# A change to a kernel

A Trainium2 kernel in Tile. Each change is traced through the code before it is run; then its result is given, and at the end why.

## The inputs

From the reference program:

~~~python
D_MODEL = 1024
BATCH = 1
SEQ = 512
DEPTH = 2
PLE_DIM = 256
HEAD_DIM = 128
GDN_HEADS = D_MODEL // 256
MOBA_HEADS = D_MODEL // 256
FOX_HEADS = D_MODEL // 128
GDN_W = GDN_HEADS * HEAD_DIM
MOBA_W = MOBA_HEADS * HEAD_DIM
FOX_W = FOX_HEADS * HEAD_DIM
MIX_W_AB = GDN_W + MOBA_W
MIX_W_C = FOX_W
CONV_K = 4
GDN_CHUNK = 64
MOBA_BLOCK = 256
MOBA_TOPK = 3
MOBA_QCHUNK = 16
FOX_QBLOCK = 128
IN_AB = 3 * GDN_W + 2 * GDN_HEADS + 3 * MOBA_W + MIX_W_AB
IN_C = 3 * FOX_W + FOX_HEADS + MIX_W_C
N_EVEN = (DEPTH + 1) // 2
N_ODD = DEPTH // 2
RMS_EPS = 1e-6
NEG = -1e30
F32 = jnp.float32
kernel_name = 'hybrid_gdn_moba_fox'
_drawn_inputs = setup_inputs
def setup_inputs(seed: int = 0) -> dict:
    key = jax.random.key(seed)
    ks = jax.random.split(key, 18)
    nrm = jax.random.normal
    dt = jnp.exp(jax.random.uniform(ks[6], (N_EVEN, GDN_HEADS), F32, np.log(1e-3), np.log(1e-1)))
    return {
        'x': nrm(ks[0], (BATCH, SEQ, D_MODEL), F32),
        'p': nrm(ks[1], (DEPTH, BATCH, SEQ, PLE_DIM), F32),
        'norm_g': 1.0 + 0.02 * nrm(ks[2], (DEPTH, D_MODEL), F32),
        'w_in_ab': nrm(ks[3], (N_EVEN, D_MODEL, IN_AB), F32) * D_MODEL ** -0.5,
        'conv_w': nrm(ks[4], (N_EVEN, CONV_K, 3 * GDN_W), F32) * CONV_K ** -0.5,
        'a_log': jnp.log(jax.random.uniform(ks[5], (N_EVEN, GDN_HEADS), F32, 1.0, 16.0)),
        'dt_bias': dt + jnp.log(-jnp.expm1(-dt)),
        'gdn_norm_g': 1.0 + 0.02 * nrm(ks[7], (N_EVEN, HEAD_DIM), F32),
        'w_out_ab': nrm(ks[8], (N_EVEN, MIX_W_AB, D_MODEL), F32) * MIX_W_AB ** -0.5,
        'w_in_c': nrm(ks[9], (N_ODD, D_MODEL, IN_C), F32) * D_MODEL ** -0.5,
        'forget_b': jax.random.uniform(ks[10], (N_ODD, FOX_HEADS), F32, 1.0, 5.0),
        'w_out_c': nrm(ks[11], (N_ODD, MIX_W_C, D_MODEL), F32) * MIX_W_C ** -0.5,
        'ple_norm_g': 1.0 + 0.02 * nrm(ks[12], (DEPTH, D_MODEL), F32),
        'w_ple_gate': nrm(ks[13], (DEPTH, D_MODEL, D_MODEL), F32) * D_MODEL ** -0.5,
        'w_ple_proj': nrm(ks[14], (DEPTH, PLE_DIM, D_MODEL), F32) * PLE_DIM ** -0.5,
        'final_g': 1.0 + 0.02 * nrm(ks[15], (D_MODEL,), F32),
    }
def setup_inputs(seed=0):
    import zlib
    import numpy as np
    out = dict(_drawn_inputs(seed))
    spreads = {}
    factors = {'norm_g': 4.312, 'gdn_norm_g': 8.0, 'ple_norm_g': 8.0, 'final_g': 2.86}
    for name, (base, spread) in spreads.items():
        noise = np.random.default_rng([zlib.crc32(name.encode()), seed]).standard_normal(out[name].shape)
        drawn = base * np.exp(spread * noise) if base else spread * noise
        out[name] = __import__('jax').numpy.asarray(drawn.astype(out[name].dtype))
    for name, factor in factors.items():
        out[name] = (out[name] * factor).astype(out[name].dtype)
    return out
~~~

## The kernel

This version passes the check below.

~~~python
import math
from contextlib import ExitStack
import concourse.bass as bass
import concourse.tile as tile
from concourse import mybir
from concourse.masks import make_identity
from concourse._compat import with_exitstack
F32 = mybir.dt.float32
F32R = mybir.dt.float32r
BF16 = mybir.dt.bfloat16
AF = mybir.ActivationFunctionType
ALU = mybir.AluOpType
AX = mybir.AxisListType
P = 128
S = 512
D = 1024
KT = D // P
NT = S // P
HD = 128
GH = 4
MH = 4
FH = 8
EPS = 1e-6
NEG = -1e30
SCALE = HD ** -0.5
@with_exitstack
def kernel_body(
    ctx: ExitStack, tc: tile.TileContext,
    x, p, norm_g, w_in_ab, conv_w, a_log, dt_bias, gdn_norm_g, w_out_ab,
    w_in_c, forget_b, w_out_c, ple_norm_g, w_ple_gate, w_ple_proj, final_g, out, dbg=None,
):
    nc = tc.nc
    V, A, G, T = nc.vector, nc.scalar, nc.gpsimd, nc.tensor
    const = ctx.enter_context(tc.tile_pool(name="const", bufs=1))
    wp = ctx.enter_context(tc.tile_pool(name="wp", bufs=1))
    gp = ctx.enter_context(tc.tile_pool(name="gp", bufs=1))
    sm = ctx.enter_context(tc.tile_pool(name="sm", bufs=1))
    dram = ctx.enter_context(tc.tile_pool(name="dram", bufs=1, space=bass.MemoryType.DRAM))
    psA = ctx.enter_context(tc.tile_pool(name="psA", bufs=4, space=bass.MemoryType.PSUM))
    psB = ctx.enter_context(tc.tile_pool(name="psB", bufs=4, space=bass.MemoryType.PSUM))
    uid = [0]
    def nm(s):
        uid[0] += 1
        return f"{s}_{uid[0]}"
    def t2(s, dt=F32, shape=(P, S)):
        return gp.tile(list(shape), dt, name=nm(s), tag="t2", bufs=66)
    def t4(s, dt=F32, shape=(P, 1024)):
        return gp.tile(list(shape), dt, name=nm(s), tag="t4", bufs=4)
    def mmps(s, shape=(P, S)):
        return psA.tile(list(shape), F32, name=nm(s), tag="mm")
    def auxps(s, shape=(P, S)):
        return psB.tile(list(shape), F32, name=nm(s), tag="aux")
    def small(s, shape, dt=F32):
        n = nm(s)
        return sm.tile(list(shape), dt, name=n, tag=n)
    def smallr(s, shape, bufs=3):
        return sm.tile(list(shape), F32, name=nm(s), tag=s, bufs=bufs)
    def dump(name, ap):
        if dbg and name in dbg:
            nc.sync.dma_start(dbg[name], ap)
    ident = const.tile([P, P], F32, name="ident")
    make_identity(nc, ident)
    identb = const.tile([P, P], BF16, name="identb")
    V.tensor_copy(identb, ident)
    ones = const.tile([P, P], F32, name="ones")
    G.memset(ones, 1.0)
    zero = const.tile([P, P], F32, name="zero")
    G.memset(zero, 0.0)
    cmask = const.tile([P, P], F32, name="cmask")
    G.affine_select(out=cmask, in_=zero, pattern=[[-1, P]], compare_op=ALU.is_ge, fill=NEG,
                    base=0, channel_multiplier=1)
    cmaskb = const.tile([P, P], BF16, name="cmaskb")
    V.tensor_copy(cmaskb, cmask)
    gmask = const.tile([P, P], F32, name="gmask")
    G.affine_select(out=gmask, in_=zero, pattern=[[1, P]], compare_op=ALU.is_ge, fill=NEG,
                    base=0, channel_multiplier=-1)
    G.memset(gmask[0:64, 64:128], NEG)
    offm = const.tile([P, P], F32, name="offm")
    G.memset(offm, 0.0)
    G.memset(offm[32:64, 0:32], 1.0)
    G.memset(offm[96:128, 64:96], 1.0)
    reset = const.tile([P, S], F32, name="reset")
    G.memset(reset, 1.0)
    G.memset(reset.rearrange("p (c i) -> p c i", i=64)[:, :, 0:1], 0.0)
    xr = {}
    for hf in range(2):
        for t in range(NT):
            xr[t, hf] = t2("xr")
            nc.sync.dma_start(xr[t, hf], x[0, t * P:(t + 1) * P, hf * 512:(hf + 1) * 512])
    NV = 81
    vrow = small("vrow", [NV, P])
    nc.sync.dma_start(vrow[0:16], norm_g.rearrange("i (f q) -> (i f) q", q=P))
    nc.sync.dma_start(vrow[16:32], ple_norm_g.rearrange("i (f q) -> (i f) q", q=P))
    nc.sync.dma_start(vrow[32:33], gdn_norm_g)
    nc.sync.dma_start(vrow[33:81], conv_w[0].rearrange("k (f q) -> (k f) q", q=P))
    gate_raw = {}
    for nme, w, c0 in (("ab", w_in_ab[0], 1536), ("f", w_in_c[0], 3072)):
        gate_raw[nme] = small("graw", [P, KT, 8])
        nc.sync.dma_start(gate_raw[nme], w[:, c0:c0 + 8].rearrange("(k q) c -> q k c", q=P))
    alog = small("alog", [32, 1])
    G.memset(alog, 0.0)
    nc.sync.dma_start(alog[0:4], a_log.rearrange("o h -> h o"))
    gbias = small("gbias", [P, 1])
    G.memset(gbias, 0.0)
    nc.sync.dma_start(gbias[0:4], dt_bias.rearrange("o h -> h o"))
    gsgn = small("gsgn", [P, 1])
    G.memset(gsgn, 1.0)
    G.memset(gsgn[64:128], -1.0)
    fbias = small("fbias", [32, 1])
    G.memset(fbias, 0.0)
    nc.sync.dma_start(fbias[0:8], forget_b.rearrange("o h -> h o"))
    vps = auxps("vps", (P, P))
    T.transpose(vps[:, 0:NV], vrow, ident[0:NV, 0:NV])
    vec = small("vec", [P, NV])
    V.tensor_copy(vec, vps[:, 0:NV])
    ng = lambda i, f: vec[:, i * 8 + f:i * 8 + f + 1]
    pg = lambda i, f: vec[:, 16 + i * 8 + f:16 + i * 8 + f + 1]
    gdng = vec[:, 32:33]
    cw = lambda k, f: vec[:, 33 + k * 12 + f:33 + k * 12 + f + 1]
    def split_act(src, scale, hi, lo):
        A.activation(hi, src, AF.Copy, scale=scale)
        V.scalar_tensor_tensor(out=lo, in0=src, scalar=scale, in1=hi.bitcast(F32),
                               op0=ALU.mult, op1=ALU.subtract)
    def wload(view, a, c):
        raw = wp.tile([P, a, c], F32, name=nm("raw"), tag="raw", bufs=2)
        nc.sync.dma_start(raw, view)
        return raw
    def wsplit(raw, a, c):
        hi = wp.tile([P, a, c], F32R, name=nm("whi"), tag="whi", bufs=3)
        lo = wp.tile([P, a, c], F32R, name=nm("wlo"), tag="wlo", bufs=3)
        A.activation(hi, raw, AF.Copy)
        G.tensor_tensor(out=lo, in0=raw, in1=hi.bitcast(F32), op=ALU.subtract)
        return hi, lo
    def wpair(w, c0):
        raw = wload(w[:, c0:c0 + 256].rearrange("(k q) c -> q k c", q=P), KT, 256)
        return [wsplit(raw[:, :, j * P:(j + 1) * P], KT, P) for j in range(2)]
    def unitT(w2, h):
        hi, lo = w2
        ps = mmps("u")
        for k in range(KT):
            hh, hl = h[k]
            T.matmul(ps, lhsT=hi[:, k, :], rhs=hh, start=(k == 0), stop=False)
            T.matmul(ps, lhsT=hi[:, k, :], rhs=hl, start=False, stop=False)
            T.matmul(ps, lhsT=lo[:, k, :], rhs=hh, start=False, stop=(k == KT - 1))
        return ps
    def rowsV(w, c0, h):
        pss = [mmps("vr") for _ in range(NT)]
        for kc in range(2):
            raw = wload(w[kc * 512:(kc + 1) * 512, c0:c0 + 512].rearrange("(k q) c -> q k c", q=P), 4, 512)
            for k2 in range(2):
                hi, lo = wsplit(raw[:, 2 * k2:2 * k2 + 2, :], 2, 512)
                for t in range(NT):
                    for j in range(2):
                        k = kc * 4 + k2 * 2 + j
                        hh, hl = (a[:, t * P:(t + 1) * P] for a in h[k])
                        T.matmul(pss[t], lhsT=hh, rhs=hi[:, j, :], start=(k == 0), stop=False)
                        T.matmul(pss[t], lhsT=hl, rhs=hi[:, j, :], start=False, stop=False)
                        T.matmul(pss[t], lhsT=hh, rhs=lo[:, j, :], start=False, stop=(k == KT - 1))
        return pss
    def newh(xs, gain):
        h = []
        for f in range(KT):
            hi, lo = t2("hhi", F32R), t2("hlo", F32R)
            split_act(xs[f], gain(f), hi, lo)
            h.append((hi, lo))
        return h
    def sumsq(xs):
        acc = None
        for f in range(KT):
            sq = t2("sq")
            A.activation(sq, xs[f], AF.Square)
            if acc is None:
                acc = sq
            else:
                G.tensor_add(sq, sq, acc)
                acc = sq
        return acc
    def rstd_of(dst, src, scale):
        V.tensor_scalar(out=dst, in0=src, scalar1=scale, scalar2=EPS, op0=ALU.mult, op1=ALU.add)
        A.activation(dst, dst, AF.Ln)
        A.activation(dst, dst, AF.Exp, scale=-0.5)
    def rstd_bc(xs):
        acc = sumsq(xs)
        ps = auxps("ssps")
        T.matmul(ps, lhsT=ones, rhs=acc, start=True, stop=True)
        r = t2("rstd")
        rstd_of(r, ps, 1.0 / D)
        return r
    def rstd_rows(r):
        ps = auxps("rrps", (P, NT, P))
        for t in range(NT):
            T.transpose(ps[:, t, :], r[:, t * P:(t + 1) * P], ident)
        rr = small("rrow", [P, NT])
        V.tensor_copy(rr, ps[:, :, 0])
        return rr
    def gate_unit(name, cols, h):
        st = t4("gst", F32R, (P, KT, P))
        V.tensor_copy(st, zero[:, None, :].to_broadcast([P, KT, P]))
        raw = gate_raw[name]
        for r0, c0, n in cols:
            A.activation(st[:, :, r0:r0 + n], raw[:, :, c0:c0 + n], AF.Copy)
            V.tensor_tensor(out=st[:, :, r0 + 32:r0 + 32 + n], in0=raw[:, :, c0:c0 + n],
                            in1=st[:, :, r0:r0 + n].bitcast(F32), op=ALU.subtract)
        ps = mmps("gate")
        for k in range(KT):
            T.matmul(ps, lhsT=st[:, k, :], rhs=h[k][0], start=(k == 0), stop=False)
            T.matmul(ps, lhsT=st[:, k, :], rhs=h[k][1], start=False, stop=(k == KT - 1))
        return ps
    def softplus(y, R):
        ab = t2("spa")
        A.activation(ab[R], y[R], AF.Abs)
        A.activation(ab[R], ab[R], AF.Exp, scale=-1.0)
        V.tensor_scalar(out=ab[R], in0=ab[R], scalar1=1.0, scalar2=None, op0=ALU.add)
        A.activation(ab[R], ab[R], AF.Ln)
        V.scalar_tensor_tensor(out=y[R], in0=y[R], scalar=0.0, in1=ab[R], op0=ALU.max, op1=ALU.add)
    def attention(qT, kT, vh, bias):
        mx, nmx, sums = smallr("mx", [P, NT]), smallr("nmx", [P, NT]), smallr("sums", [P, NT])
        pr = []
        for i in range(NT):
            n = (i + 1) * P
            ps = auxps("S")
            T.matmul(ps[:, 0:n], lhsT=qT[:, i * P:(i + 1) * P], rhs=kT[:, 0:n], start=True, stop=False)
            T.matmul(ps[:, i * P:n], lhsT=identb, rhs=cmaskb, start=False, stop=True)
            pt = t2("P")
            V.tensor_tensor_reduce(out=pt[:, 0:n], in0=ps[:, 0:n], in1=bias[:, 0:n], scale=1.0, scalar=0.0,
                                   op0=ALU.add, op1=ALU.max, accum_out=mx[:, i:i + 1])
            V.tensor_scalar(out=nmx[:, i:i + 1], in0=mx[:, i:i + 1], scalar1=-1.0, scalar2=None, op0=ALU.mult)
            A.activation(pt[:, 0:n], pt[:, 0:n], AF.Exp, bias=nmx[:, i:i + 1], accum_out=sums[:, i:i + 1])
            pr.append(pt)
        rs = smallr("rs", [P, NT])
        V.reciprocal(rs, sums)
        for i in range(NT):
            n = (i + 1) * P
            V.tensor_scalar(out=pr[i][:, 0:n], in0=pr[i][:, 0:n], scalar1=rs[:, i:i + 1], scalar2=None,
                            op0=ALU.mult)
        pts = []
        for j in range(NT):
            ps = auxps("PTp")
            for i in range(j, NT):
                T.transpose(ps[:, i * P:(i + 1) * P], pr[i][:, j * P:(j + 1) * P], ident)
            pt = t2("PT")
            A.activation(pt[:, j * P:S], ps[:, j * P:S], AF.Copy)
            pts.append(pt)
        ps = auxps("O")
        for j in range(NT):
            T.matmul(ps[:, j * P:S], lhsT=vh(j), rhs=pts[j][:, j * P:S], start=(j == 0), stop=(j == NT - 1))
        return ps
    def gated(oT, zps, rstd):
        zt = t2("z")
        V.tensor_tensor(out=zt, in0=zps, in1=rstd, op=ALU.mult)
        A.activation(zt, zt, AF.Silu)
        V.tensor_tensor(out=zt, in0=zt, in1=oT, op=ALU.mult)
        hi, lo = t2("yhi", F32R), t2("ylo", F32R)
        A.activation(hi, zt, AF.Copy)
        V.tensor_tensor(out=lo, in0=zt, in1=hi.bitcast(F32), op=ALU.subtract)
        return hi, lo
    def load_pT(i):
        rows = []
        for t in range(NT):
            r = smallr("prow", [P, 256], bufs=4)
            nc.sync.dma_start(r, p[i, 0, t * P:(t + 1) * P, :])
            rows.append(r)
        res = []
        for k in range(2):
            ps = auxps("pT")
            for t in range(NT):
                T.transpose(ps[:, t * P:(t + 1) * P], rows[t][:, k * P:(k + 1) * P], ident)
            hi, lo = t2("phi", F32R), t2("plo", F32R)
            A.activation(hi, ps, AF.Copy)
            V.tensor_tensor(out=lo, in0=ps, in1=hi.bitcast(F32), op=ALU.subtract)
            res.append((hi, lo))
        return res
    def ple_weights(i):
        res = []
        for c in range(2):
            raw = wp.tile([P, 2, 512], F32, name=nm("pw"), tag="raw", bufs=2)
            nc.sync.dma_start(raw, w_ple_proj[i, :, c * 512:(c + 1) * 512].rearrange("(k q) c -> q k c", q=P))
            hi, lo = [], []
            for k in range(2):
                a, b = t2("pwhi", F32R), t2("pwlo", F32R)
                A.activation(a, raw[:, k], AF.Copy)
                G.tensor_tensor(out=b, in0=raw[:, k], in1=a.bitcast(F32), op=ALU.subtract)
                hi.append(a)
                lo.append(b)
            res.append((hi, lo))
        return res
    xT = []
    h = []
    for f in range(KT):
        ps = auxps("xT")
        for t in range(NT):
            T.transpose(ps[:, t * P:(t + 1) * P], xr[t, f // 4][:, (f % 4) * P:(f % 4 + 1) * P], ident)
        xt = t2("x0")
        V.tensor_copy(xt, ps)
        xT.append(xt)
        hi, lo = t2("hhi", F32R), t2("hlo", F32R)
        split_act(xt, ng(0, f), hi, lo)
        h.append((hi, lo))
    rstd = rstd_bc(xT)
    gps = gate_unit("ab", [(0, 0, 4), (64, 4, 4)], h)
    gb = t2("gb")
    G.memset(gb, 0.0)
    tl = t2("tl")
    y = t2("gy")
    for r0 in (0, 64):
        A.activation(tl[r0:r0 + 32], gps[r0 + 32:r0 + 64], AF.Copy)
        V.tensor_tensor(out=y[r0:r0 + 32], in0=gps[r0:r0 + 32], in1=tl[r0:r0 + 32], op=ALU.add)
        V.tensor_tensor(out=y[r0:r0 + 32], in0=y[r0:r0 + 32], in1=rstd[r0:r0 + 32], op=ALU.mult)
        R = slice(r0, r0 + 32)
        V.tensor_scalar(out=y[R], in0=y[R], scalar1=gsgn[R], scalar2=gbias[R], op0=ALU.mult, op1=ALU.add)
        softplus(y, R)
    nea = small("nea", [32, 1])
    A.activation(nea, alog, AF.Exp)
    V.tensor_scalar(out=nea, in0=nea, scalar1=-1.0, scalar2=None, op0=ALU.mult)
    V.tensor_scalar(out=y[0:32], in0=y[0:32], scalar1=nea, scalar2=None, op0=ALU.mult)
    V.tensor_tensor_scan(out=gb[0:32], data0=reset[0:32], data1=y[0:32], initial=0.0, op0=ALU.mult, op1=ALU.add)
    A.activation(gb[64:96], y[64:96], AF.Exp, scale=-1.0)
    dump("gb", gb)
    ps = auxps("gbT", (P, NT, P))
    for t in range(NT):
        T.transpose(ps[:, t, :], gb[:, t * P:(t + 1) * P], ident)
    Gp, bp = small("Gp", [P, GH, NT]), small("bp", [P, GH, NT])
    V.tensor_copy(Gp, ps[:, :, 0:4].rearrange("p t h -> p h t"))
    V.tensor_copy(bp, ps[:, :, 64:68].rearrange("p t h -> p h t"))
    gd = dram.tile([GH, S], F32, name="gd")
    nc.gpsimd.dma_start(gd, gb[0:4])
    Gb = []
    for hh in range(GH):
        b = t2("Gb")
        nc.gpsimd.dma_start(b, gd[hh:hh + 1, :].to_broadcast([P, S]))
        Gb.append(b)
    GL = small("GL", [P, GH, NT])
    decay, EG = [], []
    for hh in range(GH):
        for c in range(2):
            V.tensor_copy(GL[c * 64:(c + 1) * 64, hh, :],
                          Gb[hh].rearrange("p (t i) -> p t i", i=P)[c * 64:(c + 1) * 64, :, c * 64 + 63])
        d = t2("decay")
        for t in range(NT):
            V.scalar_tensor_tensor(out=d[:, t * P:(t + 1) * P], in0=Gb[hh][:, t * P:(t + 1) * P],
                                   scalar=Gp[:, hh, t:t + 1], in1=gmask, op0=ALU.subtract, op1=ALU.add)
        A.activation(d, d, AF.Exp)
        decay.append(d)
        A.activation(Gb[hh], Gb[hh], AF.Exp)
        EG.append(Gb[hh])
    eGL = small("eGL", [P, GH, 8])
    for hh in range(GH):
        V.tensor_copy(eGL[:, hh, :], EG[hh].rearrange("p (c i) -> p c i", i=64)[:, :, 63])
    eGp, eGLG = small("eGp", [P, GH, NT]), small("eGLG", [P, GH, NT])
    A.activation(eGp, Gp, AF.Exp)
    V.tensor_tensor(out=GL, in0=GL, in1=Gp, op=ALU.subtract)
    A.activation(eGLG, GL, AF.Exp)
    qkv = [None] * 12
    for f0 in (4, 0, 8, 6, 2, 10):
        ws = wpair(w_in_ab[0], f0 * P)
        for j in range(2):
            f = f0 + j
            ps = unitT(ws[j], h)
            u = t2("cu")
            V.tensor_tensor(out=u, in0=ps, in1=rstd, op=ALU.mult)
            acc = t2("cacc")
            V.tensor_scalar(out=acc, in0=u, scalar1=cw(3, f), scalar2=None, op0=ALU.mult)
            for tap in range(3):
                o = 3 - tap
                V.scalar_tensor_tensor(out=acc[:, o:], in0=u[:, 0:S - o], scalar=cw(tap, f), in1=acc[:, o:],
                                       op0=ALU.mult, op1=ALU.add)
            A.activation(acc, acc, AF.Silu)
            qkv[f] = acc
    qT, kT, vT = qkv[0:4], qkv[4:8], qkv[8:12]
    dump("q0", qT[0]); dump("k0", kT[0]); dump("v0", vT[0])
    ssq, ssk = small("ssq", [P, GH, NT]), small("ssk", [P, GH, NT])
    krow, vrow_ = [], []
    for hh in range(GH):
        for src, dst, keep in ((qT, ssq, None), (kT, ssk, krow), (vT, None, vrow_)):
            ps = auxps("tr", (P, NT, P))
            for t in range(NT):
                T.transpose(ps[:, t, :], src[hh][:, t * P:(t + 1) * P], ident)
            if dst is not None:
                sq = t2("sqr", shape=(P, NT, P))
                A.activation(sq, ps, AF.Square)
                V.tensor_reduce(out=dst[:, hh, :], in_=sq, axis=AX.X, op=ALU.add)
            if keep is not None:
                r = t2("row", shape=(P, NT, P))
                V.tensor_copy(r, ps)
                keep.append(r)
    bR2, nbR2, Rinv = small("bR2", [P, GH, NT]), small("nbR2", [P, GH, NT]), small("Rinv", [P, GH, NT])
    V.tensor_scalar(out=ssk, in0=ssk, scalar1=EPS, scalar2=None, op0=ALU.add)
    V.reciprocal(bR2, ssk)
    V.tensor_tensor(out=bR2, in0=bR2, in1=bp, op=ALU.mult)
    V.tensor_scalar(out=nbR2, in0=bR2, scalar1=-1.0, scalar2=None, op0=ALU.mult)
    A.activation(Rinv, ssk, AF.Ln)
    A.activation(Rinv, Rinv, AF.Exp, scale=0.5)
    oeps = small("oeps", [P, GH, NT])
    V.tensor_scalar(out=oeps, in0=ssq, scalar1=EPS, scalar2=EPS * HD, op0=ALU.add, op1=ALU.mult)
    b3 = lambda a, hh: a[:, hh, :].unsqueeze(2).to_broadcast([P, NT, P])
    qk, kn = [], []
    kd = dram.tile([4, GH, NT, 32, 32], F32, name="kd")
    for hh in range(GH):
        a, b = t2("qk"), t2("kn")
        for t in range(NT):
            c = slice(t * P, (t + 1) * P)
            ps = auxps("kk", (P, 2, P))
            T.matmul(ps[:, 0, :], lhsT=kT[hh][:, c], rhs=kT[hh][:, c], start=True, stop=True)
            T.matmul(ps[:, 1, :], lhsT=kT[hh][:, c], rhs=qT[hh][:, c], start=True, stop=True)
            V.scalar_tensor_tensor(out=b[:, c], in0=ps[:, 0, :], scalar=bR2[:, hh, t:t + 1], in1=decay[hh][:, c],
                                   op0=ALU.mult, op1=ALU.mult)
            V.tensor_tensor(out=a[:, c], in0=ps[:, 1, :], in1=decay[hh][:, c], op=ALU.mult)
        qk.append(a)
        kn.append(b)
        for bl in range(4):
            nc.gpsimd.dma_start(kd[bl, hh].rearrange("t r c -> r t c"),
                                b.rearrange("p (t i) -> p t i", i=P)[bl * 32:(bl + 1) * 32, :, bl * 32:(bl + 1) * 32])
    NB = 64
    ub = t4("ub", shape=(NB, 32, 32))
    nc.gpsimd.dma_start(ub, kd.rearrange("b h t r c -> (b h t) r c"))
    vb = t4("vb", shape=(NB, 32, 32))
    V.tensor_copy(vb, zero[0:NB, 0:32].unsqueeze(1).to_broadcast([NB, 32, 32]))
    V.tensor_copy(vb.rearrange("p a b -> p (a b)")[:, 0:1024:33], ones[0:NB, 0:32])
    tmp = t4("tmpb", shape=(NB, 32, 32))
    for j in range(31, 0, -1):
        n = 32 - j
        tv = tmp.rearrange("p a b -> p (a b)")[:, 0:j * n].rearrange("p (a b) -> p a b", b=n)
        V.tensor_tensor(out=tv, in0=ub[:, 0:j, j:j + 1].to_broadcast([NB, j, n]),
                        in1=vb[:, j:j + 1, j:32].to_broadcast([NB, j, n]), op=ALU.mult)
        V.tensor_tensor(out=vb[:, 0:j, j:32], in0=vb[:, 0:j, j:32], in1=tv, op=ALU.subtract)
    vbT = t4("vbT", shape=(NB, 32, 32))
    V.tensor_copy(vbT, vb.rearrange("p a b -> p b a"))
    xd = dram.tile([2, 4, GH, NT, 32, 32], F32, name="xd")
    nc.gpsimd.dma_start(xd[0].rearrange("b h t r c -> (b h t) r c"), vb)
    nc.gpsimd.dma_start(xd[1].rearrange("b h t r c -> (b h t) r c"), vbT)
    zT = []
    for hh in range(GH):
        bdT, bd = t2("bdT", shape=(P, NT, P)), t2("bd", shape=(P, NT, P))
        for k, dst in ((0, bdT), (1, bd)):
            G.memset(dst, 0.0)
            for bl in range(4):
                nc.gpsimd.dma_start(dst[bl * 32:(bl + 1) * 32, :, bl * 32:(bl + 1) * 32],
                                    xd[k, bl, hh].rearrange("t r c -> r t c"))
        ps = auxps("t1", (P, NT, P))
        for t in range(NT):
            T.matmul(ps[:, t, :], lhsT=kn[hh][:, t * P:(t + 1) * P], rhs=bd[:, t, :], start=True, stop=True)
        t1 = t2("t1", shape=(P, NT, P))
        V.tensor_tensor(out=t1, in0=ps, in1=offm.unsqueeze(1).to_broadcast([P, NT, P]), op=ALU.mult)
        ps = auxps("t2", (P, NT, P))
        for t in range(NT):
            T.matmul(ps[:, t, :], lhsT=t1[:, t, :], rhs=bdT[:, t, :], start=True, stop=True)
        V.tensor_tensor(out=bdT, in0=bdT, in1=ps, op=ALU.subtract)
        zT.append(bdT)
    dump("zT0", zT[0].rearrange("p a b -> p (a b)"))
    us, wqs, kds = [], [], []
    for hh in range(GH):
        vr, kr = vrow_[hh], krow[hh]
        V.tensor_tensor(out=vr, in0=vr, in1=b3(Rinv, hh), op=ALU.mult)
        ek, kdc = t2("ek", shape=(P, NT, P)), t2("kdc", shape=(P, NT, P))
        V.tensor_tensor(out=ek, in0=kr, in1=b3(eGp, hh), op=ALU.mult)
        V.tensor_tensor(out=kdc, in0=kr, in1=b3(eGLG, hh), op=ALU.mult)
        ps = auxps("u", (P, NT, P))
        for t in range(NT):
            T.matmul(ps[:, t, :], lhsT=zT[hh][:, t, :], rhs=vr[:, t, :], start=True, stop=True)
        u = t2("u", shape=(P, NT, P))
        V.tensor_tensor(out=u, in0=ps, in1=b3(bR2, hh), op=ALU.mult)
        ps = auxps("w", (P, NT, P))
        for t in range(NT):
            T.matmul(ps[:, t, :], lhsT=ek[:, t, :], rhs=zT[hh][:, t, :], start=True, stop=True)
        wq = t4("wq", shape=(P, NT, 4, 64))
        V.tensor_tensor(out=wq[:, :, 1:3, :], in0=qT[hh].rearrange("p (t c i) -> p t c i", c=2, i=64),
                        in1=EG[hh].rearrange("p (t c i) -> p t c i", c=2, i=64), op=ALU.mult)
        A.activation(wq[:, :, 0, :], ps[:, :, 0:64], AF.Copy)
        A.activation(wq[:, :, 3, :], ps[:, :, 64:128], AF.Copy)
        us.append(u)
        wqs.append(wq)
        kds.append(kdc)
    dump("u0", us[0].rearrange("p a b -> p (a b)"))
    oTa = [t2("oTa") for _ in range(GH)]
    st = None
    for t in range(NT):
        vn = t2("vn", shape=(P, GH, P))
        o1 = t2("o1", shape=(P, GH, P))
        for c in range(2):
            n = 2 * t + c
            R = slice(c * 64, (c + 1) * 64)
            Ro = slice((1 - c) * 64, (2 - c) * 64)
            if st is not None:
                ps = auxps("ws", (P, GH, P))
                for hh in range(GH):
                    T.matmul(ps[:, hh, :], lhsT=wqs[hh][:, t, 2 * c:2 * c + 2, :], rhs=st[:, hh, :],
                             start=True, stop=True)
                A.activation(o1[R], ps[Ro], AF.Copy)
                for hh in range(GH):
                    V.scalar_tensor_tensor(out=vn[R, hh, :], in0=ps[R, hh, :], scalar=nbR2[R, hh, t:t + 1],
                                           in1=us[hh][R, t, :], op0=ALU.mult, op1=ALU.add)
            else:
                for hh in range(GH):
                    V.tensor_copy(vn[R, hh, :], us[hh][R, t, :])
                G.memset(o1[R], 0.0)
            if n < 7:
                ps = auxps("su", (P, GH, P))
                for hh in range(GH):
                    T.matmul(ps[:, hh, :], lhsT=kds[hh][R, t, :], rhs=vn[R, hh, :], start=True, stop=True)
                st2 = t2("st", shape=(P, GH, P))
                if st is None:
                    A.activation(st2, ps, AF.Copy)
                else:
                    for hh in range(GH):
                        V.scalar_tensor_tensor(out=st2[:, hh, :], in0=st[:, hh, :], scalar=eGL[:, hh, n:n + 1],
                                               in1=ps[:, hh, :], op0=ALU.mult, op1=ALU.add)
                st = st2
        ps = auxps("oi", (P, GH, P))
        for hh in range(GH):
            T.matmul(ps[:, hh, :], lhsT=qk[hh][:, t * P:(t + 1) * P], rhs=vn[:, hh, :], start=True, stop=True)
        V.tensor_tensor(out=o1, in0=ps, in1=o1, op=ALU.add)
        sq = t2("osq", shape=(P, GH, P))
        A.activation(sq, o1, AF.Square)
        r = smallr("ors", [P, GH])
        V.tensor_reduce(out=r, in_=sq, axis=AX.X, op=ALU.add)
        V.scalar_tensor_tensor(out=r, in0=r, scalar=1.0 / HD, in1=oeps[:, :, t], op0=ALU.mult, op1=ALU.add)
        A.activation(r, r, AF.Ln)
        A.activation(r, r, AF.Exp, scale=-0.5)
        V.tensor_tensor(out=o1, in0=o1, in1=r.unsqueeze(2).to_broadcast([P, GH, P]), op=ALU.mult)
        ps = auxps("oT", (P, GH, P))
        for hh in range(GH):
            T.transpose(ps[:, hh, :], o1[:, hh, :], ident)
            V.tensor_scalar(out=oTa[hh][:, t * P:(t + 1) * P], in0=ps[:, hh, :], scalar1=gdng, scalar2=None,
                            op0=ALU.mult)
    dump("oT0", oTa[0])
    rstds = t2("rstds")
    V.tensor_scalar(out=rstds, in0=rstd, scalar1=SCALE, scalar2=None, op0=ALU.mult)
    rrow = rstd_rows(rstd)
    B0 = 1544
    vrows = []
    for t, ps in enumerate(rowsV(w_in_ab[0], B0 + 1024, h)):
        vt = t2("vb")
        A.activation(vt, ps, AF.Copy, scale=rrow[:, t:t + 1])
        vrows.append(vt)
    iot = small("iot", [P, S])
    G.iota(iot, pattern=[[1, S]], base=0, channel_multiplier=0, allow_small_or_imprecise_dtypes=True)
    oTb = []
    for h0 in (0, 2):
        wq_ = wpair(w_in_ab[0], B0 + h0 * P)
        wk_ = wpair(w_in_ab[0], B0 + 512 + h0 * P)
        for j in range(2):
            hh = h0 + j
            q, k = t2("qb"), t2("kb")
            V.tensor_tensor(out=q, in0=unitT(wq_[j], h), in1=rstds, op=ALU.mult)
            V.tensor_tensor(out=k, in0=unitT(wk_[j], h), in1=rstd, op=ALU.mult)
            bias = t2("bias")
            G.tensor_scalar(out=bias, in0=iot, scalar1=2.0 ** (-8.0 * (hh + 1) / MH), scalar2=None, op0=ALU.mult)
            ps = attention(q, k, lambda i: vrows[i][:, hh * P:(hh + 1) * P], bias)
            o = t2("oTb")
            A.activation(o, ps, AF.Copy)
            oTb.append(o)
    dump("oT4", oTb[0])
    def mix_out(w_in, z0, w_out, oT, h, rstd, xT):
        y = []
        for f0 in range(0, KT, 2):
            ws = wpair(w_in, z0 + f0 * P)
            for j in range(2):
                y.append(gated(oT[f0 + j], unitT(ws[j], h), rstd))
        res = []
        for f0 in range(0, KT, 2):
            ws = wpair(w_out, f0 * P)
            for j in range(2):
                ps = unitT(ws[j], y)
                xn = t2("x1")
                V.tensor_tensor(out=xn, in0=ps, in1=xT[f0 + j], op=ALU.add)
                res.append(xn)
        return res
    pT = load_pT(0)
    pw = ple_weights(0)
    x1 = mix_out(w_in_ab[0], 3080, w_out_ab[0], oTa + oTb, h, rstd, xT)
    dump("x1", x1[0])
    h = newh(x1, lambda f: pg(0, f))
    rstd = rstd_bc(x1)
    xT = []
    for f0 in range(0, KT, 2):
        ws = wpair(w_ple_gate[0], f0 * P)
        for j in range(2):
            f = f0 + j
            pp = auxps("pp")
            whi, wlo = pw[f // 4]
            c = slice((f % 4) * P, (f % 4 + 1) * P)
            for k in range(2):
                T.matmul(pp, lhsT=whi[k][:, c], rhs=pT[k][0], start=(k == 0), stop=False)
                T.matmul(pp, lhsT=whi[k][:, c], rhs=pT[k][1], start=False, stop=False)
                T.matmul(pp, lhsT=wlo[k][:, c], rhs=pT[k][0], start=False, stop=(k == 1))
            ps = unitT(ws[j], h)
            gt = t2("gt")
            V.tensor_tensor(out=gt, in0=ps, in1=rstd, op=ALU.mult)
            A.activation(gt, gt, AF.Sigmoid)
            V.tensor_tensor(out=gt, in0=gt, in1=pp, op=ALU.mult)
            G.tensor_add(x1[f], x1[f], gt)
            xT.append(x1[f])
    dump("x2", xT[0])
    h = newh(xT, lambda f: ng(1, f))
    rstd = rstd_bc(xT)
    fps = gate_unit("f", [(0, 0, 8)], h)
    R = slice(0, 32)
    tl, y, cs = t2("ftl"), t2("fy"), t2("fcs")
    A.activation(tl[R], fps[32:64], AF.Copy)
    V.tensor_tensor(out=y[R], in0=fps[R], in1=tl[R], op=ALU.add)
    V.tensor_tensor(out=y[R], in0=y[R], in1=rstd[R], op=ALU.mult)
    V.tensor_scalar(out=y[R], in0=y[R], scalar1=fbias, scalar2=-1.0, op0=ALU.add, op1=ALU.mult)
    softplus(y, R)
    G.memset(tl[R], 1.0)
    V.tensor_tensor_scan(out=cs[R], data0=tl[R], data1=y[R], initial=0.0, op0=ALU.mult, op1=ALU.add)
    cd = dram.tile([FH, S], F32, name="cd")
    nc.gpsimd.dma_start(cd, cs[0:8])
    rstds = t2("rstds")
    V.tensor_scalar(out=rstds, in0=rstd, scalar1=SCALE, scalar2=None, op0=ALU.mult)
    rrow = rstd_rows(rstd)
    vrows = []
    for half in range(2):
        vs = []
        for t, ps in enumerate(rowsV(w_in_c[0], 2048 + half * 512, h)):
            vt = t2("vc")
            A.activation(vt, ps, AF.Copy, scale=rrow[:, t:t + 1])
            vs.append(vt)
        vrows.append(vs)
    oTc = []
    for h0 in range(0, FH, 2):
        wq_ = wpair(w_in_c[0], h0 * P)
        wk_ = wpair(w_in_c[0], 1024 + h0 * P)
        for j in range(2):
            hh = h0 + j
            q, k = t2("qc"), t2("kc")
            V.tensor_tensor(out=q, in0=unitT(wq_[j], h), in1=rstds, op=ALU.mult)
            V.tensor_tensor(out=k, in0=unitT(wk_[j], h), in1=rstd, op=ALU.mult)
            bias = t2("biasc")
            nc.gpsimd.dma_start(bias, cd[hh:hh + 1, :].to_broadcast([P, S]))
            ps = attention(q, k, lambda i: vrows[hh // 4][i][:, (hh % 4) * P:(hh % 4 + 1) * P], bias)
            o = t2("oTc")
            A.activation(o, ps, AF.Copy)
            oTc.append(o)
    pT = load_pT(1)
    pw = ple_weights(1)
    fg = small("fg", [P, D])
    nc.sync.dma_start(fg, final_g.unsqueeze(0).to_broadcast([P, D]))
    x3 = mix_out(w_in_c[0], 3080, w_out_c[0], oTc, h, rstd, xT)
    dump("x3", x3[0])
    h = newh(x3, lambda f: pg(1, f))
    rstd = rstd_bc(x3)
    rrow = rstd_rows(rstd)
    ppr = []
    for t in range(NT):
        tt = slice(t * P, (t + 1) * P)
        pr = t4("ppr")
        for c in range(2):
            pp = auxps("pp")
            whi, wlo = pw[c]
            for k in range(2):
                T.matmul(pp, lhsT=pT[k][0][:, tt], rhs=whi[k], start=(k == 0), stop=False)
                T.matmul(pp, lhsT=pT[k][1][:, tt], rhs=whi[k], start=False, stop=False)
                T.matmul(pp, lhsT=pT[k][0][:, tt], rhs=wlo[k], start=False, stop=(k == 1))
            V.tensor_copy(pr[:, c * 512:(c + 1) * 512], pp)
        ppr.append(pr)
    gw = {}
    for c in range(2):
        for kc in range(2):
            raw = wload(w_ple_gate[1, kc * 512:(kc + 1) * 512, c * 512:(c + 1) * 512]
                        .rearrange("(k q) c -> q k c", q=P), 4, 512)
            for k in range(4):
                hi, lo = t2("gwhi", F32R), t2("gwlo", F32R)
                A.activation(hi, raw[:, k], AF.Copy)
                G.tensor_tensor(out=lo, in0=raw[:, k], in1=hi.bitcast(F32), op=ALU.subtract)
                gw[kc * 4 + k, c] = (hi, lo)
    for t in range(NT):
        tt = slice(t * P, (t + 1) * P)
        xo = []
        ss = smallr("fss", [P, 2])
        for c in range(2):
            xps = auxps("x3r")
            for f in range(4):
                T.transpose(xps[:, f * P:(f + 1) * P], x3[c * 4 + f][:, tt], ident)
            ps = mmps("fg")
            for k in range(KT):
                hh, hl = h[k]
                hi, lo = gw[k, c]
                T.matmul(ps, lhsT=hh[:, tt], rhs=hi, start=(k == 0), stop=False)
                T.matmul(ps, lhsT=hl[:, tt], rhs=hi, start=False, stop=False)
                T.matmul(ps, lhsT=hh[:, tt], rhs=lo, start=False, stop=(k == KT - 1))
            gt = t2("fgt")
            A.activation(gt, ps, AF.Sigmoid, scale=rrow[:, t:t + 1])
            V.tensor_tensor(out=gt, in0=gt, in1=ppr[t][:, c * 512:(c + 1) * 512], op=ALU.mult)
            V.tensor_tensor(out=gt, in0=gt, in1=xps, op=ALU.add)
            sq = t2("fsq")
            A.activation(sq, gt, AF.Square, accum_out=ss[:, c:c + 1])
            xo.append(gt)
        r = smallr("fr", [P, 1])
        V.tensor_tensor(out=r, in0=ss[:, 0:1], in1=ss[:, 1:2], op=ALU.add)
        rstd_of(r, r, 1.0 / D)
        for c in range(2):
            V.scalar_tensor_tensor(out=xo[c], in0=xo[c], scalar=r, in1=fg[:, c * 512:(c + 1) * 512],
                                   op0=ALU.mult, op1=ALU.mult)
            nc.sync.dma_start(out[0, tt, c * 512:(c + 1) * 512], xo[c])
_INS = ["x", "p", "norm_g", "w_in_ab", "conv_w", "a_log", "dt_bias", "gdn_norm_g", "w_out_ab",
        "w_in_c", "forget_b", "w_out_c", "ple_norm_g", "w_ple_gate", "w_ple_proj", "final_g"]
_OUTS = [((1, 512, 1024), "float32")]
def kernel(**inputs):
    import numpy as _np
    import concourse.bacc as _bacc
    import concourse.tile as _tile
    from concourse import mybir as _mybir
    from concourse.bass_utils import run_bass_kernel_spmd as _run
    nc = _bacc.Bacc("TRN2", target_bir_lowering=False, num_devices=1)
    arrays, args = {}, []
    for name in _INS:
        a = _np.ascontiguousarray(inputs[name])
        arrays[f"in_{name}_dram"] = a
        args.append(nc.dram_tensor(f"in_{name}_dram", a.shape, _mybir.dt.from_np(a.dtype), kind="ExternalInput").ap())
    for i, (shape, dtype) in enumerate(_OUTS):
        dt = _mybir.dt.from_np(_np.dtype(dtype))
        args.append(nc.dram_tensor(f"out_{i}_dram", shape, dt, kind="ExternalOutput").ap())
    with _tile.TileContext(nc) as tc:
        kernel_body(tc, *args)
    r = _run(nc, [arrays], core_ids=[0])
    return r.results[0]["out_0_dram"]
~~~

## The check

Each version is built for the chip and then run in the instruction-level simulator with its race detector on. The run must end, and the outputs must be finite and agree with the reference within bounds. A version can fail by a data race, a semaphore race, a deadlock, NaN or inf, wrong values, a read of memory that it has not written, or a refusal by the build. The simulator fills memory that was never written with NaN and refuses most reads of bytes that still belong to an earlier tile. Tile gives a tile its slot at its first write; tiles of one tag take their slots in the order in which the code first writes them, while other ready work may be reordered; a deadlock over slots is found when the kernel is built. The race detector takes semaphore waits and drains, with what follows from them, as order. Queue order serves between TensorE's matmuls and transposes, except in the row-tile case below; on another engine it does not order a compute instruction's write after an earlier compute instruction's read, whatever the distance. It also counts as data races, when nothing orders them, two engines on one PSUM bank and 32-partition quadrant, reads included; two matmuls from different row tiles of one tiling mode into one bank and quadrant; and two Pool instructions in which different Q7 cores both read or both write the same 16 partitions, the cores being counted from each operand's start partition. A wait on an engine's compute instruction covers its earlier compute instructions. Most reads of SBUF or PSUM bytes last written under another tensor's name are refused, padding included.

## Change 1, to the kernel above

~~~diff
--- before.py
+++ after.py
@@ -43,7 +43,9 @@
         uid[0] += 1
         return f"{s}_{uid[0]}"
     def t2(s, dt=F32, shape=(P, S)):
-        return gp.tile(list(shape), dt, name=nm(s), tag="t2", bufs=66)
+        return gp.tile(list(shape), dt, name=nm(s), tag="t2", bufs=54)
+    def tg(s, tag, bufs, dt=F32, shape=(P, S)):
+        return gp.tile(list(shape), dt, name=nm(s), tag=tag, bufs=bufs)
     def t4(s, dt=F32, shape=(P, 1024)):
         return gp.tile(list(shape), dt, name=nm(s), tag="t4", bufs=4)
     def mmps(s, shape=(P, S)):
@@ -255,35 +257,26 @@
         V.tensor_tensor(out=lo, in0=zt, in1=hi.bitcast(F32), op=ALU.subtract)
         return hi, lo
     def load_pT(i):
-        rows = []
-        for t in range(NT):
-            r = smallr("prow", [P, 256], bufs=4)
-            nc.sync.dma_start(r, p[i, 0, t * P:(t + 1) * P, :])
-            rows.append(r)
+        rows = wp.tile([P, NT, 256], F32, name=nm("prow"), tag="raw", bufs=2)
+        nc.sync.dma_start(rows, p[i, 0].rearrange("(t q) c -> q t c", q=P))
         res = []
         for k in range(2):
             ps = auxps("pT")
             for t in range(NT):
-                T.transpose(ps[:, t * P:(t + 1) * P], rows[t][:, k * P:(k + 1) * P], ident)
-            hi, lo = t2("phi", F32R), t2("plo", F32R)
+                T.transpose(ps[:, t * P:(t + 1) * P], rows[:, t, k * P:(k + 1) * P], ident)
+            hi, lo = tg("phi", "pT", 4, F32R), tg("plo", "pT", 4, F32R)
             A.activation(hi, ps, AF.Copy)
             V.tensor_tensor(out=lo, in0=ps, in1=hi.bitcast(F32), op=ALU.subtract)
             res.append((hi, lo))
         return res
-    def ple_weights(i):
-        res = []
-        for c in range(2):
-            raw = wp.tile([P, 2, 512], F32, name=nm("pw"), tag="raw", bufs=2)
-            nc.sync.dma_start(raw, w_ple_proj[i, :, c * 512:(c + 1) * 512].rearrange("(k q) c -> q k c", q=P))
-            hi, lo = [], []
-            for k in range(2):
-                a, b = t2("pwhi", F32R), t2("pwlo", F32R)
-                A.activation(a, raw[:, k], AF.Copy)
-                G.tensor_tensor(out=b, in0=raw[:, k], in1=a.bitcast(F32), op=ALU.subtract)
-                hi.append(a)
-                lo.append(b)
-            res.append((hi, lo))
-        return res
+    def ple_weights(i, c):
+        raw = wp.tile([P, 2, 512], F32, name=nm("pw"), tag="raw", bufs=2)
+        nc.sync.dma_start(raw, w_ple_proj[i, :, c * 512:(c + 1) * 512].rearrange("(k q) c -> q k c", q=P))
+        hi = wp.tile([P, 2, 512], F32R, name=nm("pwhi"), tag="pwhi", bufs=1)
+        lo = wp.tile([P, 2, 512], F32R, name=nm("pwlo"), tag="pwlo", bufs=1)
+        A.activation(hi, raw, AF.Copy)
+        G.tensor_tensor(out=lo, in0=raw, in1=hi.bitcast(F32), op=ALU.subtract)
+        return hi, lo
     xT = []
     h = []
     for f in range(KT):
@@ -405,6 +398,7 @@
             V.scalar_tensor_tensor(out=b[:, c], in0=ps[:, 0, :], scalar=bR2[:, hh, t:t + 1], in1=decay[hh][:, c],
                                    op0=ALU.mult, op1=ALU.mult)
             V.tensor_tensor(out=a[:, c], in0=ps[:, 1, :], in1=decay[hh][:, c], op=ALU.mult)
+        V.tensor_tensor(out=qT[hh], in0=qT[hh], in1=EG[hh], op=ALU.mult)
         qk.append(a)
         kn.append(b)
         for bl in range(4):
@@ -430,7 +424,7 @@
     nc.gpsimd.dma_start(xd[1].rearrange("b h t r c -> (b h t) r c"), vbT)
     zT = []
     for hh in range(GH):
-        bdT, bd = t2("bdT", shape=(P, NT, P)), t2("bd", shape=(P, NT, P))
+        bdT, bd = tg("bdT", "bdT", 4, shape=(P, NT, P)), tg("bd", "bd", 2, shape=(P, NT, P))
         for k, dst in ((0, bdT), (1, bd)):
             G.memset(dst, 0.0)
             for bl in range(4):
@@ -463,8 +457,7 @@
         for t in range(NT):
             T.matmul(ps[:, t, :], lhsT=ek[:, t, :], rhs=zT[hh][:, t, :], start=True, stop=True)
         wq = t4("wq", shape=(P, NT, 4, 64))
-        V.tensor_tensor(out=wq[:, :, 1:3, :], in0=qT[hh].rearrange("p (t c i) -> p t c i", c=2, i=64),
-                        in1=EG[hh].rearrange("p (t c i) -> p t c i", c=2, i=64), op=ALU.mult)
+        G.tensor_copy(wq[:, :, 1:3, :], qT[hh].rearrange("p (t c i) -> p t c i", c=2, i=64))
         A.activation(wq[:, :, 0, :], ps[:, :, 0:64], AF.Copy)
         A.activation(wq[:, :, 3, :], ps[:, :, 64:128], AF.Copy)
         us.append(u)
@@ -532,8 +525,6 @@
         vt = t2("vb")
         A.activation(vt, ps, AF.Copy, scale=rrow[:, t:t + 1])
         vrows.append(vt)
-    iot = small("iot", [P, S])
-    G.iota(iot, pattern=[[1, S]], base=0, channel_multiplier=0, allow_small_or_imprecise_dtypes=True)
     oTb = []
     for h0 in (0, 2):
         wq_ = wpair(w_in_ab[0], B0 + h0 * P)
@@ -543,8 +534,9 @@
             q, k = t2("qb"), t2("kb")
             V.tensor_tensor(out=q, in0=unitT(wq_[j], h), in1=rstds, op=ALU.mult)
             V.tensor_tensor(out=k, in0=unitT(wk_[j], h), in1=rstd, op=ALU.mult)
-            bias = t2("bias")
-            G.tensor_scalar(out=bias, in0=iot, scalar1=2.0 ** (-8.0 * (hh + 1) / MH), scalar2=None, op0=ALU.mult)
+            bias = tg("bias", "bias", 2)
+            G.iota(bias, pattern=[[1, S]], base=0, channel_multiplier=0, allow_small_or_imprecise_dtypes=True)
+            G.tensor_scalar(out=bias, in0=bias, scalar1=2.0 ** (-8.0 * (hh + 1) / MH), scalar2=None, op0=ALU.mult)
             ps = attention(q, k, lambda i: vrows[i][:, hh * P:(hh + 1) * P], bias)
             o = t2("oTb")
             A.activation(o, ps, AF.Copy)
@@ -565,10 +557,9 @@
                 V.tensor_tensor(out=xn, in0=ps, in1=xT[f0 + j], op=ALU.add)
                 res.append(xn)
         return res
-    pT = load_pT(0)
-    pw = ple_weights(0)
     x1 = mix_out(w_in_ab[0], 3080, w_out_ab[0], oTa + oTb, h, rstd, xT)
     dump("x1", x1[0])
+    pT = load_pT(0)
     h = newh(x1, lambda f: pg(0, f))
     rstd = rstd_bc(x1)
     xT = []
@@ -577,12 +568,13 @@
         for j in range(2):
             f = f0 + j
             pp = auxps("pp")
-            whi, wlo = pw[f // 4]
+            if f % 4 == 0:
+                whi, wlo = ple_weights(0, f // 4)
             c = slice((f % 4) * P, (f % 4 + 1) * P)
             for k in range(2):
-                T.matmul(pp, lhsT=whi[k][:, c], rhs=pT[k][0], start=(k == 0), stop=False)
-                T.matmul(pp, lhsT=whi[k][:, c], rhs=pT[k][1], start=False, stop=False)
-                T.matmul(pp, lhsT=wlo[k][:, c], rhs=pT[k][0], start=False, stop=(k == 1))
+                T.matmul(pp, lhsT=whi[:, k, c], rhs=pT[k][0], start=(k == 0), stop=False)
+                T.matmul(pp, lhsT=whi[:, k, c], rhs=pT[k][1], start=False, stop=False)
+                T.matmul(pp, lhsT=wlo[:, k, c], rhs=pT[k][0], start=False, stop=(k == 1))
             ps = unitT(ws[j], h)
             gt = t2("gt")
             V.tensor_tensor(out=gt, in0=ps, in1=rstd, op=ALU.mult)
@@ -625,34 +617,34 @@
             q, k = t2("qc"), t2("kc")
             V.tensor_tensor(out=q, in0=unitT(wq_[j], h), in1=rstds, op=ALU.mult)
             V.tensor_tensor(out=k, in0=unitT(wk_[j], h), in1=rstd, op=ALU.mult)
-            bias = t2("biasc")
+            bias = tg("biasc", "bias", 2)
             nc.gpsimd.dma_start(bias, cd[hh:hh + 1, :].to_broadcast([P, S]))
             ps = attention(q, k, lambda i: vrows[hh // 4][i][:, (hh % 4) * P:(hh % 4 + 1) * P], bias)
             o = t2("oTc")
             A.activation(o, ps, AF.Copy)
             oTc.append(o)
-    pT = load_pT(1)
-    pw = ple_weights(1)
-    fg = small("fg", [P, D])
-    nc.sync.dma_start(fg, final_g.unsqueeze(0).to_broadcast([P, D]))
     x3 = mix_out(w_in_c[0], 3080, w_out_c[0], oTc, h, rstd, xT)
     dump("x3", x3[0])
     h = newh(x3, lambda f: pg(1, f))
     rstd = rstd_bc(x3)
     rrow = rstd_rows(rstd)
-    ppr = []
-    for t in range(NT):
-        tt = slice(t * P, (t + 1) * P)
-        pr = t4("ppr")
-        for c in range(2):
+    pT = load_pT(1)
+    ppr = [t4("ppr") for t in range(NT)]
+    for c in range(2):
+        whi, wlo = ple_weights(1, c)
+        for t in range(NT):
+            tt = slice(t * P, (t + 1) * P)
             pp = auxps("pp")
-            whi, wlo = pw[c]
             for k in range(2):
-                T.matmul(pp, lhsT=pT[k][0][:, tt], rhs=whi[k], start=(k == 0), stop=False)
-                T.matmul(pp, lhsT=pT[k][1][:, tt], rhs=whi[k], start=False, stop=False)
-                T.matmul(pp, lhsT=pT[k][0][:, tt], rhs=wlo[k], start=False, stop=(k == 1))
-            V.tensor_copy(pr[:, c * 512:(c + 1) * 512], pp)
-        ppr.append(pr)
+                T.matmul(pp, lhsT=pT[k][0][:, tt], rhs=whi[:, k], start=(k == 0), stop=False)
+                T.matmul(pp, lhsT=pT[k][1][:, tt], rhs=whi[:, k], start=False, stop=False)
+                T.matmul(pp, lhsT=pT[k][0][:, tt], rhs=wlo[:, k], start=False, stop=(k == 1))
+            V.tensor_copy(ppr[t][:, c * 512:(c + 1) * 512], pp)
+    fg = []
+    for c in range(2):
+        fgt = t2("fg")
+        nc.sync.dma_start(fgt, final_g[c * 512:(c + 1) * 512].unsqueeze(0).to_broadcast([P, 512]))
+        fg.append(fgt)
     gw = {}
     for c in range(2):
         for kc in range(2):
@@ -689,7 +681,7 @@
         V.tensor_tensor(out=r, in0=ss[:, 0:1], in1=ss[:, 1:2], op=ALU.add)
         rstd_of(r, r, 1.0 / D)
         for c in range(2):
-            V.scalar_tensor_tensor(out=xo[c], in0=xo[c], scalar=r, in1=fg[:, c * 512:(c + 1) * 512],
+            V.scalar_tensor_tensor(out=xo[c], in0=xo[c], scalar=r, in1=fg[c],
                                    op0=ALU.mult, op1=ALU.mult)
             nc.sync.dma_start(out[0, tt, c * 512:(c + 1) * 512], xo[c])
 _INS = ["x", "p", "norm_g", "w_in_ab", "conv_w", "a_log", "dt_bias", "gdn_norm_g", "w_out_ab",
~~~

### Trace

1. The diff, hunk by hunk.
- `t2`: tag "t2" goes from 66 slots to 54. A helper `tg` gives other tags.
- `load_pT`: one [P,4,256] tile in tag "raw" replaces four "prow" tiles. The phi/plo tiles move to tag "pT", 4 slots.
- `ple_weights(i, c)`: one half per call, with tags "pwhi" and "pwlo", one slot each.
- `qT[hh]` is multiplied in place by `EG[hh]` in the kk loop.
- `bdT` gets 4 slots and `bd` 2 in tags of their own.
- `wq[:, :, 1:3, :]` is filled by a Pool copy.
- `iot` is removed, and iota writes into `bias`, tag "bias", 2 slots.
- `load_pT(0)` moves after `mix_out`, and `ple_weights` is called at f = 0 and 4.
- `biasc` moves to tag "bias". `load_pT(1)` moves, the `ppr` loops are swapped, and `fg` becomes two t2 tiles.

2. Space: does it still fit? A t2 slot is 512 fp32, or 2048 bytes per partition. Removed: 12 t2 slots (24576), four prow (4096), iot (2048) and fg (4096), 34816 in all. Added: bdT 8192, bd 4096, bias 4096, pT 8192, pwhi 4096 and pwlo 4096, 32768 in all. The total shrinks by 2048 bytes, so space closes.

3. `load_pT` and `ple_weights`. The rows tile is P×4×256, 4 KiB, no larger than the other raw tiles (8 KiB for wpair). Its DMA writes all four t blocks before the transposes read `rows[:, t, ...]`. The four phi/plo tiles of call 0 are last read at f = 7 of the first PLE loop, before call 1 writes. The pwhi slot for half 1 is written at f = 4, after the f = 3 matmuls on half 0, which need nothing from half 1. `whi[:, k, c]` is a [P,128] block, matching the old `whi[k][:, c]`.

4. `qT` in place. Its readers in its kk trip are the matmuls into `ps[:, 1, :]`, traced before the multiply. Tile tracks that write-after-read. The squares for `ssq` were taken earlier from unscaled q. The wq copy then yields q·EG, the same value as before. The copy has SBUF operands on both sides, and GpSimd has no access only to PSUM. `eGL` read EG earlier. Values hold.

5. `bdT`/`bd`. `zT` holds four bdT tiles, which meets 4 slots exactly. `bd` is read only by the t1 matmuls of its own trip, so two slots rotate. The memset writes each tile whole before the block DMAs.

6. `bias`. Iota writes 0..511 and the scaling is elementwise in place, so each Q7 core reads partitions that it wrote itself. Each tile's last reader is the fourth `tensor_tensor_reduce` of its head. Two slots rotate, and the DMA version in layer 1 rotates likewise.

7. `ppr`: four t4 slots are asked for, with first writes at c = 0 for t = 0..3. The earlier t4 tiles (ub, vb, tmpb, vbT, the four wq, gst) are all dead by then. The c = 1 half writes other columns of the same tiles. This rotates.

8. Question: do 54 t2 slots suffice in layer 0? After the input: xT 8 + h 16 + rstd 1 = 25. With Gb 4, decay 4 and qkv 12 this is 45. In the transposes, krow and vrow add 8 while vT frees 4; the last trip peaks near 51 with its square, ending at 49. The kk loop adds 2 (a, b) and then frees kT, decay and EG of its head: 51 at most, ending at 45. The t1 loop frees the kn tiles, leaving 41. The u/ek/kdc loop peaks at 44 and ends at 37. The scan adds vn, o1, osq, st, st2 and oTa, about 46. Layer 0 attention holds 25 + oTa 4 + rstds 1 + vrows 4 + oTb 3 + up to 11, or 48. These fit.

9. Layer 1 attention at hh = 3: xT 8, h 16, rstd, rstds, vrows 8, oTc 3, and about 11 of q, k, P, PT and o, giving 48. At hh = 7 the first vrows half is gone, so again 48. `mix_out` starts from 33 and gains one per gated head, with a peak of 43. These fit too.

10. The tail. After `newh(x3, ...)`, x3 holds 8 and h 16, making 24; rstd dies after `rstd_rows`. `fgt = t2("fg")` adds 2, so 26. Then `hi, lo = t2("gwhi", F32R), t2("gwlo", F32R)` runs for c in 2, kc in 2 and k in 4: 16 pairs, 32 tiles. The total is 58 against 54 slots. With 66 slots and fg in "sm" it was 56, leaving 10 for fgt and fsq.

11. Question: can any of the 26 or the first gw tiles be freed in time? With 26 held, the 28th gw tile takes slot 54 and the 29th waits.
- Order: pairs (k, c) go as c = 0, k 0..7 (16 tiles), then c = 1, k 0..5 (12 tiles). So `gw[6, 1]` has no slot.
- `gw[k, 0]` is read at t = 0..3, and h likewise. The t = 0, c = 1 matmul group needs `gw[6, 1]` and `gw[7, 1]`, and each `fgt` is first written after all gw tiles in tag order.
- Without `fgt` nothing reads `ps` or `xps`, so the 4 mm and 4 aux banks fill and stop. The x3 transposes reach t = 1, c = 1 at most, while x3 is needed to t = 3. The fg tiles are read only after `fgt`.
So no t2 tile is released, whatever order ready work takes.

12. Remaining places: `fg[c]` is [P,512], written by its DMA before use. `final_g[c*512:(c+1)*512].unsqueeze(0)` has the right shape. No illegal operand shows.

13. Forecast: the `gw[6, 1]` write waits for a t2 slot that only instructions behind it could free. This cycle is certain on every schedule and is met when the kernel is built, before any run. Nothing else found would come earlier, so a deadlock is expected.

Verdict before the run: it deadlocks (chance of passing: 3 in 100).

### Result

The version deadlocked.

~~~text
DeadlockException: Deadlock detected!
Tile gwhi_1126_5436 (needed by I-5438, InstActivation from kernel.py::655) is waiting for a slot of tag 't2' of pool 'gp' (bufs=54); all of that tag's slots are held by fg_1092_5368, fg_1093_5370, gwhi_1095_5374, gwhi_1097_5378, gwhi_1099_5382, gwhi_1101_5386, gwhi_1104_5392, gwhi_1106_5396, gwhi_1108_5400, gwhi_1110_5404, gwhi_1113_5410, gwhi_1115_5414, gwhi_1117_5418, gwhi_1119_5422, gwhi_1122_5428, gwhi_1124_5432, gwlo_1096_5375, gwlo_1098_5379, gwlo_1100_5383, gwlo_1102_5387, gwlo_1105_5393, gwlo_1107_5397, gwlo_1109_5401, gwlo_1111_5405, gwlo_1114_5411, gwlo_1116_5415, gwlo_1118_5419, gwl [cut]
Tile x3r_1151_5609 (needed by I-5610, InstMatmult from kernel.py::665) is waiting for a slot of tag 'aux' of pool 'psB' (bufs=4); all of that tag's slots are held by x3r_1131_5445, x3r_1135_5481, x3r_1141_5527, x3r_1145_5563.
Tile fg_1152_5614 (needed by I-5615, InstMatmult from kernel.py::670) is waiting for a slot of tag 'mm' of pool 'psA' (bufs=4); all of that tag's slots are held by fg_1132_5450, fg_1136_5486, fg_1142_5532, fg_1146_5568.
If the tiles on a line above must be live at the same time, raise bufs= for their tag or give some of them another tag.
  line 705, in kernel: with _tile.TileContext(nc) as tc:
~~~

## Trying a fix

Step 11 found it: `gwhi_1126_5436` is the waiting `gw[6, 1]` write on tag 't2', bufs=54. The four x3r 'aux' and four fg 'mm' holders are its stalled banks. The t2 holder list is cut. One repair is slots outside t2; idle `bdT` and `pT` supply eight.

~~~diff
--- before.py
+++ after.py
@@ -652,5 +652,8 @@
                         .rearrange("(k q) c -> q k c", q=P), 4, 512)
             for k in range(4):
-                hi, lo = t2("gwhi", F32R), t2("gwlo", F32R)
+                if c == 1 and kc == 1:
+                    hi, lo = tg("gwhi", "bdT", 4, F32R), tg("gwlo", "pT", 4, F32R)
+                else:
+                    hi, lo = t2("gwhi", F32R), t2("gwlo", F32R)
                 A.activation(hi, raw[:, k], AF.Copy)
                 G.tensor_tensor(out=lo, in0=raw[:, k], in1=hi.bitcast(F32), op=ALU.subtract)
~~~

The tail now holds x3 8, h 16, fg 2 and 24 gw tiles in t2, 50 of 54. Four slots rotate for two `fgt` and two `fsq` tiles, and each `fsq` frees at once. The `bdT` readers ended in layer 0 and the `pT` readers end with `ppr`. Every reused 2048-byte slot is written whole, and the space total is unchanged. What remains is a race or value fault that the build deadlock hid; none is seen. Chance of passing: 91 in 100.

The patched version passed the check.

The run confirms that eight gw tiles in idle tags break the slot cycle; the patched version was not run on a chip. Slots outside "t2" are one repair and not the only kind: the message also names a higher `bufs` for the tag, which the space must allow. The patch cures the fault for the check. It keeps the smaller "t2", but leaves 4 of its slots for `fgt` and `fsq`, where the kernel before the change had 10. The two fg tiles could take the idle "bd" slots as well; no run tried that.

## Why change 1 failed

Tiles live at once in one tag need a slot each, unless something that can run before the waiting write frees one. By the check's terms, a tile takes its slot at its first write, and the first writes of a tag follow code order, so a full tag cannot be passed by a later tile. Before the change, 66 slots with `fg` in "sm" left room for `fgt` and `fsq`.

On a chip. The build stops while the instructions are being ordered, so no program exists and nothing reaches a chip.

The trace in hindsight. The forecast was right. Steps 10 and 11 decided it, the first by the count against the slots and the second by the cycle and the stalled PSUM banks. The build of the failing version stopped first, so its values were not computed there. The patched version keeps the in-place `qT` multiply and the iota into `bias`, and it passed, so no second fault showed.

To carry over. When a change lowers a shared tag's `bufs` or moves tiles into it, count that tag's live tiles at each phase, the last included, and check whether the waiting tile's slot can be freed only by code behind it.
